# Transformer layer with state-space mixing, attention and mixture-of-experts feed-forward

A Trainium2 kernel in raw Bass, and a series of changes to it. Each change is traced through the code, then its result is given.

The kernel runs one layer in fp32 on 512 prompt tokens and 8 sample tokens, with one hand-written instruction stream per engine. The tensor engine writes its products to the eight PSUM banks, the Activation engine and VectorE empty them, Pool does the rotary products and the indirect DMAs, and the sync engine loads weights and stores results. After projections, a chunked state-space scan and attention, a router builds lists of up to 96 rows per expert block. Each block gathers its rows, turns them, forms gate, up and down products, and scatters the result, with `j` choosing between two gate, up and row buffers. Named semaphores order everything: each wait states how many increments of a producer must have been counted.

## The inputs

The reference program's inputs, by name, type and shape:

~~~text
x_prompt: float32 [1, 512, 2048]
x_sample: float32 [8, 1, 2048]
cache_k: float32 [1, 8, 1024, 8, 128]
cache_v: float32 [1, 8, 1024, 8, 128]
state_ssm_re: float32 [1, 8, 64, 64]
state_ssm_im: float32 [1, 8, 64, 64]
g_mix_norm: float32 [1, 2048]
w_in: float32 [1, 2048, 4096]
ssm_a_re: float32 [1, 64, 64]
ssm_a_im: float32 [1, 64, 64]
ssm_log_dt: float32 [1, 64]
ssm_b_re: float32 [1, 64, 64, 16]
ssm_b_im: float32 [1, 64, 64, 16]
ssm_c_re: float32 [1, 64, 16, 64]
ssm_c_im: float32 [1, 64, 16, 64]
ssm_d: float32 [1, 64, 16]
w_glu: float32 [1, 1024, 1024]
g_ssm_out: float32 [1, 1024]
g_attn_out: float32 [1, 1024]
w_out: float32 [1, 2048, 2048]
g_ffn_norm: float32 [1, 2048]
w_router_group: float32 [1, 2048, 4]
b_router_group: float32 [1, 4]
w_router_expert: float32 [1, 2048, 4, 8]
b_router_expert: float32 [1, 4, 8]
w_expert_gate: float32 [1, 32, 2048, 512]
w_expert_up: float32 [1, 32, 2048, 512]
w_expert_down: float32 [1, 32, 512, 2048]
g_final: float32 [2048]
~~~

## The kernel

This version passes the check below. Parts that the changes do not touch are left out, as marked.

~~~python
from contextlib import ExitStack
import concourse.bass as bass
from concourse import mybir
F32 = mybir.dt.float32
F16 = mybir.dt.float16
U32 = mybir.dt.uint32
ALU = mybir.AluOpType
ACT = mybir.ActivationFunctionType
X = mybir.AxisListType.X
P = 128
DM = 2048
KT_D = DM // P
SEQ, NS = 512, 8
T = SEQ + NS
HALF = T // 2
NH, DH = 8, 128
PAIRS = 32
CHUNK = 4
NCH = SEQ // CHUNK
KEYS = 256
NE, EPG, NG, FF = 32, 8, 4, 512
CAP = 96
MAXB = -(-T // CAP)
NOV = (2 * T) // CAP
NBLK = NE + NOV
LISTG = 7
EPS = 1e-6
SCALE = DH ** -0.5
MAGIC = 12582912.0
PI = 3.14159265358979
TWO_PI = (6.28125, 0.0019350051879882812, 3.019916e-07)
BIG = 4096.0
# ... lines 33 to 46 left out
def build(nc, t):
    at = layout()
    ctx = ExitStack()
    with ctx:
        arena_t = ctx.enter_context(nc.sbuf_tensor("arena", [P, at["end"]], F32))
        psum_t = ctx.enter_context(nc.psum_tensor("psum", [P, 8 * 512], F32))
        arena = arena_t[:, :]
        ps = psum_t[:, :].rearrange("p (b n) -> p b n", b=8)
        def sem(name):
            return ctx.enter_context(nc.semaphore(name))
        def view(off, n):
            return arena[:, off:off + n]
        def region(name, n, shift=0):
            return view(at[name] + shift, n)
        def dram(name, shape):
            return nc.dram_tensor(name, shape, F32, kind="Internal").ap()
# ... lines 63 to 87 left out
        NP = 1056
# ... lines 89 to 204 left out
        s_finl = [sem(f"final_loaded{j}") for j in range(2)]
        s_held = sem("pool_waited")
        s_gf = sem("g_final_loaded")
        class Cols:
            def __init__(self, base):
                self.at = base
            def __call__(self, n):
                self.at += n
                return view(self.at - n, n)
# ... lines 214 to 240 left out
        G20 = [rt(20).rearrange("p (t g) -> p t g", t=5) for _ in range(4)]
        ovt, ovt2 = (rt(NOV * NE).rearrange("p (o e) -> p o e", o=NOV) for _ in range(2))
        assert rt.at <= ms + 3 * DM
        assert col.at <= at["gmix"]
        glu_w = region("W", 4096).rearrange("p (s n) -> p s n", s=4)
        y3 = [ps[:, 2 * b, :].rearrange("p (c j) -> p c j", j=CHUNK) for b in range(2)]
        u3 = u[:, :, 0:SEQ].rearrange("p t (c j) -> p t c j", j=CHUNK)
        fx = [view(slots[0] + 6144 * b, DM) for b in range(2)]
        fy = [view(slots[0] + 6144 * b + DM, 2 * DM).rearrange("p (j n) -> p j n", j=2) for b in range(2)]
        fjunk, fg = view(slots[2], DM), view(slots[2] + DM, DM)
        fstat = stat[:, 0:10].rearrange("p (s n) -> p s n", s=2)
        TOKS = [P, P, P, P, NS]
        def pair(n):
            return ps[:, 2 * (n % 2):2 * (n % 2) + 2, 0:HALF]
        def halves(ap):
            return ap.rearrange("p (h n) -> p h n", h=2)
        def wide(ap, shape):
            return ap.to_broadcast(shape)
        def overflow_blocks(eng):
            eng.wait_ge(s_idx, NBLK // LISTG)
            return eng.value_load(ovexp_i[0:1, NOV:NOV + 1], min_val=0, max_val=NOV)
        def first(n):
            return type(n) is int and n == 0
        def blocks(eng, body):
            for j in range(2):
                body(j, j, 0)
            with eng.Fori(1, NE // 2) as it:
                for j in range(2):
                    body(it * 2 + j, j, it)
            more = overflow_blocks(eng)
            with eng.Fori(NE // 2, NBLK // 2) as it:
                for j in range(2):
                    with eng.If(it * 2 + (j - NE) < more):
                        body(it * 2 + j, j, it)
            return more
        block = ctx.enter_context(nc.Block())
        @block.sync
        def _(sp):
            for c in range(4):
                sp.dma_start(xg[:, 4 * c:4 * c + 4, :], t["x_cols"][:, 4 * c:4 * c + 4, :]).then_inc(s_x[c], 16)
                if c == 0:
                    sp.dma_start(view(0, 2 * P), t["c_mats"]).then_inc(s_const, 16)
# ... lines 283 to 285 left out
            def load_w(n, src):
                sp.dma_start(wring[:, n % 2].rearrange("p k n -> p (k n)"), src).then_inc(s_w[n % 2], 16)
# ... lines 288 to 290 left out
            sp.dma_start(braw, t["ssm_b_chan"]).then_inc(s_braw, 16)
            with sp.Fori(1, 16) as it:
                for j in range(2):
                    sp.wait_ge(s_proj, it * 2 + (j - 1))
# ... lines 295 to 309 left out
            with nc.allow_non_contiguous_dma(reason="one column per state"):
                for r in range(2):
                    sp.dma_start(t["state_out"][:, r, :, 0:1], xs[:, r, :, NCH:NCH + 1]).then_inc(s_out, 16)
                    sp.dma_start(t["state_out"][:, r, :, 1:9], xns[:, r]).then_inc(s_out, 16)
            sp.wait_ge(s_o, NH)
            for n in range(2):
# ... lines 316 to 330 left out
            for b in range(4, NS):
                sp.wait_ge(s_spv, b - 3)
                sp.dma_start(vc[:, b % 4].rearrange("p f n -> p (f n)"), t["v_cache"][b]).then_inc(s_vc[b % 4], 16)
            sp.wait_ge(s_spv, NS)
            sp.dma_start(x2, t["x_cols"]).then_inc(s_x2l, 16)
            for n in range(2, 16):
# ... lines 337 to 344 left out
            def gate_up(e, j):
                sp.dma_start(wg[j], t["w_gate"][bass.ds(e, 1)].rearrange("o (p k) n -> (o p) k n", k=16)
                             ).then_inc(s_e["g"][j], 16)
            def up(e, j):
                sp.dma_start(wu[j], t["w_up"][bass.ds(e, 1)].rearrange("o (p k) n -> (o p) k n", k=16)
                             ).then_inc(s_e["u"][j], 16)
            def down(e):
                sp.dma_start(wd, t["w_down"][bass.ds(e, 1)].rearrange("o (k p) n -> p (o k) n", k=4)
                             ).then_inc(s_e["d"][0], 16)
# ... lines 354 to 358 left out
            for i, n in enumerate(TOKS):
                sp.wait_ge(s_trev, 4 * (i + 1))
                sp.dma_start(x2_rows[P * i:P * i + n, :], x2row[0:n, :]).then_inc(s_x2st, 16)
                sp.wait_ge(s_hr, i + 1)
                sp.dma_start(h_rows[P * i:P * i + n, :], hrow[0:n, :]).then_inc(s_hst, 16)
            sp.wait_ge(s_lg, 5)
            up(1, 1)
            sp.wait_ge(s_dn, 1)
            down(1)
            def loads(e, j, it):
                sp.wait_ge(s_ga, it * 2 + (j - 1))
                gate_up(e, j)
                sp.wait_ge(s_up, it * 2 + (j - 1))
                up(e, j)
                sp.wait_ge(s_dn, it * 2 + j)
                down(e)
# ... lines 375 to 378 left out
            with sp.Fori(NE // 2, NBLK // 2) as it:
                for j in range(2):
                    with sp.If(it * 2 + (j - NE) < more):
                        e = sp.value_load(ovexp_i[0:1, bass.ds(it * 2 + (j - NE), 1)], min_val=0, max_val=NE - 1)
                        loads(e, j, it)
            sp.wait_ge(s_dn, more + NE)
            sp.wait_ge(s_sct, more * 16 + 16 * NE)
            sp.wait_ge(s_x2st, 16 * 5)
            sp.dma_start(fg, t["g_final"].to_broadcast([P, DM])).then_inc(s_gf, 16)
# ... lines 388 to 405 left out
            sp.wait_ge(s_vout, 16)
            sp.wait_ge(s_hst, 16 * 5)
        @block.tensor
        def _(pe):
# ... lines 410 to 418 left out
            def product(n, w, rhs, k0, kn, stop=True):
                for kk in range(k0, kn):
                    for h in range(2):
                        last = mm(pair(n)[:, h, :], w(kk), rhs(kk)[:, HALF * h:HALF * (h + 1)],
                                  start=(kk == 0), stop=(kk == kn - 1 and stop))
                return last
            def proj(j, count, freed):
                pe.wait_ge(s_w[j], count)
                if freed is not None:
                    pe.wait_ge(*freed)
                product(j, lambda kk: wring[:, j, kk, :], lambda kk: xg[:, kk, :], 0, 16).then_inc(s_proj, 1)
# ... lines 430 to 435 left out
            for n in range(4):
                ri, c0, bank = n // 2, 4 * (n % 2), 4 * (1 - n % 2)
                if n >= 2:
                    pe.wait_ge(s_injev, 4 * (n - 1))
                for ct in range(4):
                    for j in range(CHUNK):
                        for r in range(4):
# ... lines 443 to 445 left out
                            if ct == 3 and j == CHUNK - 1:
                                last.then_inc(s_inj, 1)
            pe.wait_ge(s_injev, 12)
            for n in range(16):
                for r in range(4):
                    last = mm(ps[:, 4 + r, NS * n:NS * (n + 1)], bw[32 * r:32 * r + 32, 0, n // 8, n % 8, :],
                              u[32 * r:32 * r + 32, n % 8, SEQ:T], start=True, stop=True)
                    if n == 15:
                        last.then_inc(s_inj, 1)
            pe.wait_ge(s_injev, 16)
            for n in (8, 9):
                proj(n % 2, 16 * (n // 2 + 1), (s_uev, n - 1))
# ... lines 458 to 460 left out
            pe.wait_ge(s_rope, 24)
            pe.wait_ge(s_injev, 20)
            for n in range(8):
                j, hh = n // 2, n % 2
# ... lines 465 to 470 left out
            def scores(a):
                h, qt = a // 4, a % 4
                if a >= 4:
                    pe.wait_ge(s_msk, a - 3)
                mm(ps[:, qt, 0:P * (qt + 1)], q[:, h, P * qt:P * (qt + 1)], k[:, h, 0:P * (qt + 1)],
                   start=True, stop=True).then_inc(s_sco, 1)
            def turn(a):
                pe.wait_ge(s_p, a + 1)
                if a >= 2:
                    pe.wait_ge(s_ptev, a - 1)
                for j in range(a % 4 + 1):
                    last = pe.transpose(ps[:, 4 + a % 2, P * j:P * (j + 1)], sc[:, a % 2, P * j:P * (j + 1)], ident)
                last.then_inc(s_pt, 1)
            def weigh(h):
                pe.wait_ge(s_ptev, 4 * h + 4)
                if h >= 2:
                    pe.wait_ge(s_oev, h - 1)
                for j in range(4):
                    last = mm(ps[:, 6 + h % 2, P * j:SEQ].rearrange("p (a n) -> p a n", n=P),
                              vrows[:, j, P * h:P * (h + 1)], pt[:, j:4, j, :], start=(j == 0), stop=(j == 3))
                last.then_inc(s_o, 1)
# ... lines 492 to 512 left out
            for ct in range(8):
                b = ct % 2
                if ct >= 2:
                    pe.wait_ge(s_z, ct - 1)
                for lag in range(CHUNK):
                    mm(y3[b][:, :, lag:CHUNK], lagk[:, ct, lag, :], u3[:, ct, :, 0:CHUNK - lag],
# ... lines 519 to 535 left out
            def sum_sq(n, squares, done, banks):
                pe.wait_ge(squares, n + 1)
                for h in range(2):
                    last = mm(ps[:, banks + h, 0:HALF], ones, glu_q[:, n % 2, HALF * h:HALF * (h + 1)],
                              start=(n == 0), stop=(n == 7))
                last.then_inc(done, 1)
# ... lines 542 to 594 left out
            for i, n in enumerate(TOKS):
# ... lines 596 to 605 left out
                last.then_inc(s_lg, 1)
            pe.wait_ge(s_rb, 1)
            for i in range(6):
                for ii in range(min(i, 4) + 1):
# ... lines 610 to 622 left out
            def turn_rows(n, j, count):
                pe.wait_ge(s_gat, n * 16 + 16)
                rows = xrow[0:CAP, :].rearrange("p (m k) -> p k m", k=16)
                for g in range(4):
                    if count is not None or g >= 2:
                        pe.wait_ge(s_xte, (0 if count is None else count) + (g - 1))
                    for m in range(5 * g, min(5 * g + 5, 16)):
                        last = pe.transpose(ps[:, g % 2, CAP * (m - 5 * g):CAP * (m - 5 * g + 1)], rows[:, m, :],
                                            ident[0:CAP, 0:CAP])
                    last.then_inc(s_xt, 1)
            def expert(n, j, it):
                pe.wait_ge(s_e["g"][j], it * 16 + 16)
                pe.wait_ge(s_xte, n * 4 + 4)
                for m in range(4):
                    for kk in range(16):
                        last = mm(ps[:, 2, CAP * m:CAP * (m + 1)], wg[j][:, kk, P * m:P * (m + 1)],
                                  xtr[:, j, kk, :], start=(kk == 0), stop=(kk == 15))
                last.then_inc(s_ga, 1)
                pe.wait_ge(s_e["u"][j], it * 16 + 16)
                for m in range(4):
                    for kk in range(16):
                        last = mm(ps[:, 3, CAP * m:CAP * (m + 1)], wu[j][:, kk, P * m:P * (m + 1)],
                                  xtr[:, j, kk, :], start=(kk == 0), stop=(kk == 15))
                last.then_inc(s_up, 1)
                turn_rows(n + 1, 1 - j, n * 4 + 4)
                pe.wait_ge(s_e["d"][0], n * 16 + 16)
                pe.wait_ge(s_ac, n + 1)
                if not first(n):
                    pe.wait_ge(s_yv, n * 4)
                for c in range(4):
                    for kk in range(4):
                        last = mm(ps[0:CAP, 4 + c, :], actt[:, kk, :], wd[:, kk, 512 * c:512 * (c + 1)],
                                  start=(kk == 0), stop=(kk == 3))
                    if c == 3:
                        last.then_inc(s_dn, 1)
                    last = None
            pe.wait_ge(s_idx, NBLK // LISTG)
            turn_rows(0, 0, None)
            blocks(pe, expert)
        @block.scalar
        def _(act):
            A = act.activation
            act.wait_ge(s_set, 1)
            act.wait_ge(s_par, 16)
            A(par[:, 2, :], par[:, 2, :], ACT.Exp).then_inc(s_lact, 1)
            act.wait_ge(s_const, 32)
            for c in range(4):
                act.wait_ge(s_x[c], 16)
                if c >= 2:
                    act.wait_ge(s_ss, c - 1)
                A(sq[:, c % 2], xg[:, 4 * c:4 * c + 4, :], ACT.Square).then_inc(s_sq, 1)
                act.wait_ge(s_sq, c + 1)
                for kk in range(4 * c, 4 * c + 4):
                    last = A(xg[:, kk, :], xg[:, kk, :], ACT.Copy, scale=gmix[:, kk:kk + 1])
                last.then_inc(s_xg, 1)
                if c == 1:
                    act.wait_ge(s_ldve, 1)
                    A(tmp[2], tmp[0], ACT.Exp).then_inc(s_lact, 1)
            act.wait_ge(s_ss, 4)
            A(halves(rstd), ps[:, 4:6, 0:HALF], ACT.Sqrt, bias=eps, scale=1.0 / DM).then_inc(s_root, 1)
            act.wait_ge(s_ldve, 2)
            A(tmp[5], tmp[4], ACT.Sin).then_inc(s_lact, 1)
            A(tmp[6], tmp[4], ACT.Sin, scale=0.5).then_inc(s_lact, 1)
            act.wait_ge(s_bw, 1)
            for n in range(4):
                ri, c0, bank = n // 2, 4 * (n % 2), 4 * (1 - n % 2)
                act.wait_ge(s_inj, 4 * (n + 1))
                for r in range(4):
                    A(xs[:, ri, 4 * c0 + r:4 * c0 + r + 13:4, 1:NCH + 1],
                      ps[:, bank + r, :].rearrange("p (c n) -> p c n", c=4), ACT.Copy).then_inc(s_injev, 1)
            act.wait_ge(s_inj, 20)
            for r in range(4):
                A(xns[:, :, r:r + 29:4, :], ps[:, 4 + r, 0:16 * NS].rearrange("p (r c n) -> p r c n", r=2, c=8),
                  ACT.Copy).then_inc(s_injev, 1)
            for m in range(24):
                act.wait_ge(s_proj, m + 9)
                if m >= 2:
                    act.wait_ge(s_rope, m - 1)
                if m == 0:
                    act.wait_ge(s_ldve, 4)
                    act.wait_ge(s_bw, 1)
                if m < 16:
                    A(halves(rope_in[0:64, m % 2, 1]), pair(m)[64:128], ACT.Copy)
                    A(halves(rope_in[64:128, m % 2, 1]), pair(m)[0:64], ACT.Copy)
                A(halves(rope_in[:, m % 2, 0]), pair(m), ACT.Copy).then_inc(s_qev, 1)
            for n in range(8):
                act.wait_ge(s_vr, n + 1)
                if n == 0:
                    act.wait_ge(s_proj, 32)
                A(vrows[:, n // 2, 512 * (n % 2):512 * (n % 2 + 1)], ps[:, 4 + n % 4, :], ACT.Copy).then_inc(s_vrev, 1)
            def exps(a):
                act.wait_ge(s_mx, a + 1)
                w = P * (a % 4 + 1)
                A(sc[:, a % 2, 0:w], sc[:, a % 2, 0:w], ACT.Exp, bias=stat[:, a:a + 1], scale=SCALE).then_inc(s_exp, 1)
            def turned(a):
                act.wait_ge(s_pt, a + 1)
                if a % 4 == 0 and a:
                    act.wait_ge(s_o, a // 4)
                qt = a % 4
                A(pt[:, qt, 0:qt + 1, :], ps[:, 4 + a % 2, 0:P * (qt + 1)].rearrange("p (j n) -> p j n", n=P),
                  ACT.Copy).then_inc(s_ptev, 1)
            def head_out(h):
                act.wait_ge(s_o, h + 1)
                A(q[:, h, 0:SEQ], ps[:, 6 + h % 2, :], ACT.Copy).then_inc(s_oev, 1)
            for a in range(4 * NH):
                exps(a)
# ... lines 729 to 740 left out
            for ct in range(8):
                act.wait_ge(s_y, ct + 1)
                A(u[:, ct, 0:SEQ], ps[:, 2 * (ct % 2), :], ACT.Gelu_apprx_tanh)
                A(u[:, ct, SEQ:T], ps[:, 2 * (ct % 2) + 1, 0:NS], ACT.Gelu_apprx_tanh).then_inc(s_z, 1)
            def squares(n, src, ready, count, freed, freed_at, done):
                act.wait_ge(ready, count)
                if freed_at > 0:
                    act.wait_ge(freed, freed_at)
                A(glu_q[:, n % 2], src[:, n, :], ACT.Square).then_inc(done, 1)
# ... lines 750 to 756 left out
            squares(7, z2, s_z2, 8, s_zss, 6, s_zsq)
            act.wait_ge(s_skey, NS)
            A(smp_key, ps[:, 6, 0:128], ACT.Copy).then_inc(s_skev, 1)
            act.wait_ge(s_smx, 1)
            A(smp_soft[0:64], smp_soft[0:64], ACT.Exp, bias=stat[0:64, 40:41], scale=SCALE).then_inc(s_sexp, 1)
            act.wait_ge(s_zss, 8)
            A(halves(rz), ps[:, 4:6, 0:HALF], ACT.Sqrt, bias=eps, scale=1.0 / (8 * P)).then_inc(s_zrt, 1)
            act.wait_ge(s_stp, 1)
            A(smp_pt, ps[:, 6, 0:128], ACT.Copy)
            A(smp_new, ps[:, 6, P:P + 64], ACT.Copy).then_inc(s_stpc, 1)
            for n in range(8):
                squares(n, q, s_so, 1, s_oss, n - 1, s_osq)
# ... lines 769 to 771 left out
            for i, n in enumerate(TOKS):
                if i:
                    act.wait_ge(s_hr, i)
                    act.wait_ge(s_x2st, 16 * i)
                    act.wait_ge(s_hst, 16 * i)
                for g in range(4):
                    act.wait_ge(s_tr, 4 * i + g + 1)
                    A(x2row[0:n, 512 * g:512 * (g + 1)], ps[0:n, 4 + g, :], ACT.Copy).then_inc(s_trev, 1)
                act.wait_ge(s_trev, 4 * i + 4)
                A(hrow[0:n, :], x2row[0:n, :], ACT.Square, accum_out=row_sum[0:n, i:i + 1]).then_inc(s_act, 1)
                act.wait_ge(s_act, i + 1)
                A(row_sum[0:n, i:i + 1], row_sum[0:n, i:i + 1], ACT.Sqrt, bias=eps[0:n], scale=1.0 / DM
                  ).then_inc(s_rss, 1)
            act.wait_ge(s_ra, 1)
            A(G20[2], G20[2], ACT.Exp).then_inc(s_ra, 1)
            act.wait_ge(s_ra, 3)
            A(S5c[5], S5c[5], ACT.Exp).then_inc(s_ra, 1)
            def rows_turned(n, j):
                for g in range(4):
                    act.wait_ge(s_xt, n * 4 + (g + 1))
                    w = min(5, 16 - 5 * g)
                    A(xtr[:, j, 5 * g:5 * g + w, :], ps[:, g % 2, 0:CAP * w].rearrange("p (k n) -> p k n", n=CAP),
                      ACT.Copy).then_inc(s_xte, 1)
            def expert(n, j, it):
                act.wait_ge(s_ga, n + 1)
                if not first(n):
                    act.wait_ge(s_ac, n)
                A(sil, ps[:, 2, 0:4 * CAP], ACT.Silu).then_inc(s_si, 1)
                rows_turned(n + 1, 1 - j)
            rows_turned(0, 0)
            more = blocks(act, expert)
            for i, n in enumerate(TOKS):
                act.wait_ge(s_fin, i + 1)
                A(fjunk[0:n], fx[i % 2][0:n], ACT.Square, accum_out=fstat[0:n, 0, i:i + 1]).then_inc(s_fq, 1)
                act.wait_ge(s_fq, i + 1)
                A(fstat[0:n, 0, i:i + 1], fstat[0:n, 0, i:i + 1], ACT.Sqrt, bias=eps[0:n], scale=1.0 / DM
                  ).then_inc(s_fr, 1)
        @block.gpsimd
        def _(pool):
            chain = [0]
            def link(ins):
                chain[0] += 1
                ins.then_inc(s_pool, 1)
                pool.wait_ge(s_pool, chain[0])
            tt = pool.tensor_tensor
            def complex_product(outs, a, b, t, negated=False):
                (ar, ai), (br, bi), (tr, ti) = a, b, t
                s1, s2 = (ALU.add, ALU.subtract) if negated else (ALU.subtract, ALU.add)
                tt(tr, ar, br, ALU.mult)
                link(tt(ti, ai, bi, ALU.mult))
                link(tt(outs[0], tr, ti, s1))
                tt(tr, ai, br, ALU.mult)
                link(tt(ti, ar, bi, ALU.mult))
                link(tt(outs[1], tr, ti, s2))
            pool.wait_ge(s_ldve, 3)
            pool.wait_ge(s_braw, 16)
            flat = [[bw[:, kk, r].rearrange("p c n -> p (c n)") for r in range(2)] for kk in range(CHUNK)]
            two = (tmp[4][:, 0:1024], tmp[5][:, 0:1024])
            complex_product(flat[0], (braw[:, 0], braw[:, 1]), (cre[:, 0:1024], cim[:, 0:1024]), two)
            for kk in range(1, CHUNK):
                complex_product(flat[kk], flat[kk - 1], (lre[:, 0:1024], lim[:, 0:1024]), two)
            tt(two[0][:, 0:1], two[0][:, 0:1], two[0][:, 0:1], ALU.mult).then_inc(s_bw, 1)
            pool.wait_ge(s_rstd, 1)
            pool.wait_ge(s_rc, 16)
            pool.wait_ge(s_bw, 1)
            tt(cosr, cos, rstd, ALU.mult)
            link(tt(sinr, sin, rstd, ALU.mult))
            for m in range(24):
                pool.wait_ge(s_qev, m + 1)
                dst = (q, k, v)[m // 8][:, m % 8, :]
                if m < 16:
                    if m == 0:
                        pool.wait_ge(s_inj, 20)
                    tt(rope_t[:, 0], rope_in[:, m % 2, 0], cosr, ALU.mult)
                    link(tt(rope_t[:, 1], rope_in[:, m % 2, 1], sinr, ALU.mult))
                    tt(dst, rope_t[:, 0], rope_t[:, 1], ALU.add).then_inc(s_rope, 1)
                    pool.wait_ge(s_rope, m + 1)
                else:
                    tt(dst, rope_in[:, m % 2, 0], rstd, ALU.mult).then_inc(s_rope, 1)
            pool.wait_ge(s_proj, 32)
            pool.wait_ge(s_rope, 24)
            pool.wait_ge(s_state, 1)
            link(pool.memset(lagk, 0.0))
            pool.wait_ge(s_c, 16 * 3)
            link(pool.tensor_scalar(cw[:, 0, 1], cw[:, 0, 1], -1.0, None, ALU.mult))
            def over(ap):
                return ap.unsqueeze(2).to_broadcast([P, PAIRS, 32])
            lam = (over(lamp[:, 0]), over(lamp[:, 1]))
            for kk in range(1, CHUNK + 1):
                complex_product((cw[:, kk, 0], cw[:, kk, 1]), (cw[:, kk - 1, 0], cw[:, kk - 1, 1]), lam, bt, True)
            tr, ti = bt
            cr, ci = over(coef[:, 0]), over(coef[:, 1])
            tt(tr, bst[:, 0], cr, ALU.mult)
            link(tt(ti, bst[:, 1], ci, ALU.mult))
            link(tt(tr, tr, ti, ALU.subtract))
            link(tt(ti, bst[:, 0], ci, ALU.mult))
            link(pool.tensor_copy(bst[:, 0], tr))
            link(tt(tr, bst[:, 1], cr, ALU.mult))
            tt(bst[:, 1], tr, ti, ALU.add).then_inc(s_cw, 1)
            pool.wait_ge(s_cw, 1)
            pool.memset(stat[:, 63:64], 0.0).then_inc(s_lagc, 1)
            def held():
                pool.sem_inc(s_held, 1)
            def gather(n, j):
                pool.wait_ge(s_ic, n + 1)
                held()
                pool.indirect_dma_start(
                    out=xrow[0:CAP, :], out_offset=None, in_=h_rows,
                    in_offset=bass.IndirectOffsetOnAxis(ap=idx_now[0:CAP, j:j + 1], axis=0),
                    bounds_check=T - 1, oob_is_err=False).then_inc(s_gat, 16)
            def expert(n, j, it):
                pool.wait_ge(s_xt, n * 4 + 4)
                gather(n + 1, 1 - j)
                pool.wait_ge(s_yv, n * 4 + 4)
                held()
                pool.indirect_dma_start(
                    out=y_rows, out_offset=bass.IndirectOffsetOnAxis(ap=idx_now[0:CAP, 2 + j:3 + j], axis=0),
                    in_=yrow[0:CAP, :], in_offset=None,
                    bounds_check=2 * T - 1, oob_is_err=False).then_inc(s_sct, 16)
            pool.wait_ge(s_z0, 1)
            pool.wait_ge(s_hst, 16 * 5)
            gather(0, 0)
            blocks(pool, expert)
        @block.vector
        def _(dve):
            tt, ts, stt = dve.tensor_tensor, dve.tensor_scalar, dve.scalar_tensor_tensor
            chain = [0]
            def link(ins):
                chain[0] += 1
                ins.then_inc(s_dve, 1)
                dve.wait_ge(s_dve, chain[0])
            dve.memset(eps, EPS).then_inc(s_set, 1)
            ar, ai, dt = par[:, 0], par[:, 1], par[:, 2]
            dve.wait_ge(s_lact, 1)
            tt(tmp[0], ar, dt, ALU.mult).then_inc(s_ldve, 1)
            link(tt(tmp[1], ai, dt, ALU.mult))
# ... lines 908 to 959 left out
            dve.wait_ge(s_bw, 1)
            dve.memset(xs[:, :, :, 0:1], 0.0).then_inc(s_scan, 1)
            dve.wait_ge(s_injev, 20)
            dve.wait_ge(s_ldve, 4)
            def column(c):
                return xs[:, :, :, bass.ds(c, 1)].rearrange("p r i o -> p r (i o)")
# ... lines 966 to 976 left out
            r1, i1 = lamp[:, 0], lamp[:, 1]
            def by_sample(ap):
                return ap.unsqueeze(2).to_broadcast([P, PAIRS, NS])
            t0, t1 = scan_s[:, 0], scan_s[:, 1]
# ... lines 981 to 986 left out
            link(tt(xns[:, 1], xns[:, 1], t1[:, 1], ALU.add))
            dve.wait_ge(s_scan, 4 * NCH + 1)
            dve.memset(stat, 0.0).then_inc(s_state, 1)
            dve.wait_ge(s_rope, 24)
            def sample(ap):
                return ap[:, :, SEQ:T].rearrange("p h b -> p b h")
            tt(prod.rearrange("p (b h) -> p b h", b=NS), sample(q), sample(k), ALU.mult).then_inc(s_samp, 1)
            dve.tensor_copy(vsamp.rearrange("p (b h) -> p b h", b=NS), sample(v)).then_inc(s_samp, 1)
            def mask(a):
                qt = a % 4
                w = P * (qt + 1)
                dve.wait_ge(s_sco, a + 1)
                if a >= 2:
                    dve.wait_ge(s_pt, a - 1)
                tt(sc[:, a % 2, 0:w], ps[:, qt, 0:w], branch_neg[:, 512 - w:512], ALU.add).then_inc(s_msk, 1)
                dve.wait_ge(s_msk, a + 1)
                link(dve.tensor_reduce(stat[:, a:a + 1], sc[:, a % 2, 0:w], X, ALU.max))
                ts(stat[:, a:a + 1], stat[:, a:a + 1], -SCALE, None, ALU.mult).then_inc(s_mx, 1)
            def weights(a):
                w = P * (a % 4 + 1)
                dve.wait_ge(s_exp, a + 1)
                link(stt(sc[:, a % 2, 0:w], sc[:, a % 2, 0:w], 1.0, branch_n[:, 512 - w:512], ALU.mult, ALU.mult,
                         accum_out=stat[:, 32 + a % 2:33 + a % 2]))
                link(dve.reciprocal(stat[:, 34 + a % 2:35 + a % 2], stat[:, 32 + a % 2:33 + a % 2]))
                ts(sc[:, a % 2, 0:w], sc[:, a % 2, 0:w], stat[:, 34 + a % 2:35 + a % 2], None, ALU.mult).then_inc(s_p, 1)
            dve.wait_ge(s_attc, 16)
            dve.wait_ge(s_state, 1)
# ... lines 1014 to 1041 left out
            dve.wait_ge(s_stpc, 1)
            dve.wait_ge(s_spv, NS)
            link(tt(smp_new, smp_new, vsamp, ALU.mult))
            link(tt(smp_new, ps[:, 7, 0:64], smp_new, ALU.add))
            dve.tensor_copy(sample(q), smp_new.rearrange("p (b h) -> p b h", b=NS)).then_inc(s_so, 1)
            dve.wait_ge(s_ort, 1)
            link(dve.reciprocal(ro, ro))
# ... lines 1049 to 1068 left out
            dve.wait_ge(s_x2st, 16 * 5)
            dve.wait_ge(s_hst, 16 * 5)
            def full(ap, n):
                return ap.unsqueeze(2).to_broadcast([P, 5, n])
            def every(ap, n):
                return ap.unsqueeze(1).to_broadcast([P, 5, n])
            def first_max(src, n, m, lower, index, hot):
                link(dve.tensor_reduce(m, src, X, ALU.max))
                link(tt(lower, src, full(m, n), ALU.is_lt))
                link(stt(lower, lower, 1000.0, every(iota_b[:, 0:n], n), ALU.mult, ALU.add))
                link(dve.tensor_reduce(index, lower, X, ALU.min))
                link(tt(hot, every(iota_b[:, 0:n], n), full(index, n), ALU.is_equal))
# ... lines 1081 to 1096 left out
            link(tt(L32[5], L32[5], full(valid, NE), ALU.mult))
            tt(m16, L32[2], L32[5], ALU.add).then_inc(s_rb, 1)
            dve.wait_ge(s_ra, 4)
            link(ts(S5c[9], ex, 1.0, None, ALU.add))
# ... lines 1101 to 1148 left out
            link(dve.tensor_copy(rv16[:, :, :, 1:2], full(S5c[17], NBLK).unsqueeze(3)))
            dve.memset(idx_g[:, NBLK:NBLK + 1], int(BIG) - 1)
            link(dve.memset(idx_s[:, NBLK:NBLK + 1], int(BIG) - 1))
            def select(g):
                if g:
                    dve.wait_ge(s_lst, g)
                tt(sel16, iota_s.unsqueeze(1).unsqueeze(1).to_broadcast([P, 5, LISTG, CAP]),
                   posblk[:, :, LISTG * g:LISTG * (g + 1)].unsqueeze(3).to_broadcast([P, 5, LISTG, CAP]),
                   ALU.is_equal).then_inc(s_sel, 1)
            def lists(g):
                dve.wait_ge(s_lst, g + 1)
                src = ps[0:CAP, 4 + g % 2, 0:2 * LISTG].rearrange("p (b c) -> p b c", c=2)
                none = E32[5][0:CAP, 0:2 * LISTG].rearrange("p (b c) -> p b c", c=2)
                link(ts(none, src, 0.0, BIG, ALU.is_equal, ALU.mult))
                stt(idx_s[0:CAP, LISTG * g:LISTG * (g + 1)].unsqueeze(2), src[:, :, 0:1], -1.0, none[:, :, 0:1],
                    ALU.add, ALU.add)
                stt(idx_g[0:CAP, LISTG * g:LISTG * (g + 1)].unsqueeze(2), src[:, :, 1:2], -1.0, none[:, :, 1:2],
                    ALU.add, ALU.add).then_inc(s_idx, 1)
                dve.wait_ge(s_idx, g + 1)
            for g in range(NBLK // LISTG):
                select(g)
                lists(g)
            def index_columns(n, j):
                dve.tensor_copy(idx_now[0:CAP, j:j + 1], idx_g[0:CAP, bass.ds(n, 1)])
                dve.tensor_copy(idx_now[0:CAP, 2 + j:3 + j], idx_s[0:CAP, bass.ds(n, 1)]).then_inc(s_ic, 1)
            dve.memset(xrow, 0.0).then_inc(s_z0, 1)
            index_columns(0, 0)
            def expert(n, j, it):
                if not first(n):
                    dve.wait_ge(s_sct, n * 16)
                index_columns(n + 1, 1 - j)
                dve.wait_ge(s_si, n + 1)
                dve.wait_ge(s_up, n + 1)
                tt(actt.rearrange("p m n -> p (m n)"), sil, ps[:, 3, 0:4 * CAP], ALU.mult).then_inc(s_ac, 1)
                dve.wait_ge(s_dn, n + 1)
                for c in range(4):
                    dve.tensor_copy(yrow[0:CAP, 512 * c:512 * (c + 1)], ps[0:CAP, 4 + c, :]).then_inc(s_yv, 1)
            blocks(dve, expert)
            dve.wait_ge(s_gf, 16)
            for i, n in enumerate(TOKS):
                b = i % 2
                dve.wait_ge(s_finl[b], 32 * (i // 2 + 1))
                for j in range(2):
                    ins = stt(fx[b][0:n], fy[b][0:n, j, :], gate_w[0:n, i, j:j + 1], fx[b][0:n], ALU.mult, ALU.add)
                    if j == 0:
# ... lines 1194 to 1198 left out
def key_positions(past):
    import numpy as np
    dist = [d for d in range(1, past + 1)
            if d <= 128 or (d % 4 == 0 and d <= 512) or (d % 16 == 0 and d <= 2048)]
    many = [(d <= 128) + (d % 4 == 0 and d <= 512) + (d % 16 == 0 and d <= 2048) for d in dist]
    assert len(dist) == KEYS
    return past - np.array(dist), np.array(many + [3], np.float32)
def constants():
    import numpy as np
    c = {}
    c["c_mats"] = np.concatenate([np.eye(P), np.ones((P, P))], 1).astype(np.float32)
# ... lines 1210 to 1222 left out
    c["c_sample"] = np.tile(key_positions(1024)[1], (64, 1)).astype(np.float32)
    tok = P * np.arange(5)[None, :] + np.arange(P)[:, None]
    c["c_router"] = np.concatenate([np.tile(np.arange(NBLK), (P, 1)), np.tile(np.arange(1, CAP + 1), (P, 1)),
                                    tok < T, np.minimum(tok, T)], 1).astype(np.float32)
    return c
def host_inputs(a):
    import numpy as np
    d = constants()
    x = np.concatenate([a["x_prompt"][0], a["x_sample"][:, 0]], 0)
    d["x_cols"] = x.T.reshape(16, P, T).transpose(1, 0, 2)
    d["w_in"] = a["w_in"][0].reshape(16, P, 32, P).transpose(2, 1, 0, 3).reshape(32, P, DM)
    d["w_glu"] = a["w_glu"][0].reshape(8, P, 8, P).transpose(2, 1, 0, 3).reshape(8, P, 1024)
    d["w_out"] = a["w_out"][0].reshape(16, P, 16, P).transpose(2, 1, 0, 3).reshape(16, P, DM)
    g, n, p = 64, 64, 16
    cols = lambda v: v.reshape(-1, P).T
    d["g_cols"] = np.concatenate([cols(a["g_mix_norm"][0]), cols(a["g_ssm_out"][0]), cols(a["g_attn_out"][0]),
                                  cols(a["g_ffn_norm"][0]), cols(a["ssm_d"][0].reshape(-1))], 1)
    par = []
    for v in (a["ssm_a_re"][0], a["ssm_a_im"][0], np.broadcast_to(a["ssm_log_dt"][0][:, None], (g, n))):
        chan = v.reshape(8, 4, 2 * n).transpose(1, 0, 2)
        chan = np.repeat(chan[:, None], 32, 1).reshape(P, 1024)
        par.append(np.concatenate([chan, v.reshape(PAIRS, 2 * n).T], 1))
    d["ssm_par"] = np.stack(par, 1)
    def chan_blocks(b):
        out = np.zeros((4, 2, p, 8, 2, n), np.float32)
        b = b.reshape(8, 4, 2, n, p)
        for s in range(2):
            out[:, s, :, :, s, :] = b[:, :, s].transpose(1, 3, 0, 2)
        return out.reshape(P, 1024)
    def state_blocks(b):
        out = np.zeros((2, n, PAIRS, 2, p), np.float32)
        b = b.reshape(PAIRS, 2, n, p)
        for s in range(2):
            out[s, :, :, s] = b[:, s].transpose(1, 0, 2)
        return out.reshape(P, PAIRS, 32)
    d["ssm_b_chan"] = np.stack([chan_blocks(a["ssm_b_re"][0]), chan_blocks(a["ssm_b_im"][0])], 1)
    d["ssm_b_state"] = np.stack([state_blocks(a["ssm_b_re"][0]), state_blocks(a["ssm_b_im"][0])], 1)
    d["ssm_c"] = np.stack([state_blocks(a["ssm_c_re"][0].transpose(0, 2, 1)),
                           state_blocks(a["ssm_c_im"][0].transpose(0, 2, 1))], 1)
    st = lambda s: s[0].reshape(NS, PAIRS, P).transpose(2, 1, 0)
    d["ssm_x0"] = np.stack([st(a["state_ssm_re"]), st(a["state_ssm_im"])], 1)
    rows = key_positions(a["cache_k"].shape[2])[0]
    ck, cv = a["cache_k"][0][:, rows], a["cache_v"][0][:, rows]
    d["k_cache"] = ck.transpose(0, 3, 2, 1).reshape(NS, P, DM)
    d["v_cache"] = cv.reshape(NS, 2, P, 1024).transpose(0, 2, 1, 3).reshape(NS, P, DM)
    wr = np.concatenate([a["w_router_group"][0], a["w_router_expert"][0].reshape(DM, NE)], 1)
    d["w_router"] = wr.reshape(16, P, 36).transpose(1, 0, 2).reshape(P, 576)
    d["b_router"] = np.concatenate([a["b_router_group"][0], a["b_router_expert"][0].reshape(-1)])[None]
    d["g_ffn"], d["g_final"] = a["g_ffn_norm"], a["g_final"][None]
    d["w_gate"], d["w_up"], d["w_down"] = a["w_expert_gate"][0], a["w_expert_up"][0], a["w_expert_down"][0]
    return {f"{k}_in": np.ascontiguousarray(v) for k, v in d.items()}
OUTS = {"y_out": (T, DM), "k_out": (P, NH, T), "v_out": (P, NH, T), "state_out": (P, 2, PAIRS, 9)}
def kernel(**inputs):
    import numpy as np
    import concourse.bacc as bacc
    from concourse.bass_utils import run_bass_kernel_spmd
    arrays = host_inputs({name: np.asarray(v) for name, v in inputs.items()})
    nc = bacc.Bacc("TRN2", target_bir_lowering=False, num_devices=1)
    t = {}
    for name, v in arrays.items():
        t[name[:-3]] = nc.dram_tensor(name, v.shape, F32, kind="ExternalInput").ap()
    for name, shape in OUTS.items():
        t[name] = nc.dram_tensor(name, shape, F32, kind="ExternalOutput").ap()
    build(nc, t)
    r = run_bass_kernel_spmd(nc, [arrays], core_ids=[0]).results[0]
    y = r["y_out"]
    kv = []
    for name in ("k_out", "v_out"):
        m = np.asarray(r[name]).transpose(2, 1, 0)
        kv.append((m[:SEQ][None, None], m[SEQ:][None, :, None]))
    states = np.asarray(r["state_out"]).transpose(3, 1, 2, 0).reshape(9, 2, 64, 64)
    return (y[:SEQ][None], y[SEQ:][:, None], kv[0][0], kv[1][0], states[0:1, 0][None], states[0:1, 1][None],
            kv[0][1], kv[1][1], states[1:, 0][None], states[1:, 1][None])
~~~

## The check

Each version is built for the chip and then run in the instruction-level simulator with its race detector on. The run must end, and the outputs must be finite and agree with the reference within bounds. A version can fail by a data race (a PSUM bank conflict among them), a semaphore race, a deadlock, NaN or inf, wrong values, a read of memory that it has not written, or a refusal by the build. The simulator fills memory that was never written with NaN and refuses most reads of bytes that still belong to an earlier tile.

## Change 1, to the kernel above

~~~diff
--- before.py
+++ after.py
@@ -841,7 +841,7 @@
                 dst = (q, k, v)[m // 8][:, m % 8, :]
                 if m < 16:
                     if m == 0:
-                        pool.wait_ge(s_inj, 20)
+                        pool.wait_ge(s_inj, 17)
                     tt(rope_t[:, 0], rope_in[:, m % 2, 0], cosr, ALU.mult)
                     link(tt(rope_t[:, 1], rope_in[:, m % 2, 1], sinr, ALU.mult))
                     tt(dst, rope_t[:, 0], rope_t[:, 1], ALU.add).then_inc(s_rope, 1)
~~~

The change lowers the `s_inj` count that Pool waits for before its first rotary product from 20 to 17. Two things are to be checked: whether every matmul that reads memory overwritten by `rope_t` or `q` is still ordered before Pool's first write, and whether the `s_qev` wait, through the Activation engine's own `s_inj` waits, supplies any ordering that the lower count no longer states.

`s_inj` reaches 16 in the tensor engine's loop over `n in range(4)`, which adds one for each `r` when `ct == 3 and j == CHUNK - 1`. The loop over `n in range(16)` adds four more, one for each `r` at `n == 15`. Matmuls complete in program order, so a count of 17 marks `r` = 0 at `n == 15`. It leaves out exactly three matmuls, `r` = 1, 2 and 3, which read `bw` and `u`.

Pool meets `pool.wait_ge(s_qev, m + 1)` first, with `m` = 0, so one increment of `s_qev` must exist before it goes on. That increment comes from `A(halves(rope_in[:, m % 2, 0]), pair(m), ACT.Copy).then_inc(s_qev, 1)`. The Activation engine runs its stream in order: `act.wait_ge(s_inj, 20)`, then the four `xns` copies, and only then the loop over `m`.

A count of one on `s_qev` therefore already means that `s_inj` stood at 20. The three remaining matmuls are complete before Pool writes `rope_t[:, 0]`, and before `dst`, which is `q[:, 0, :]`, follows it.

Verdict: it passes the check.

Result: the version passed the check.

## Change 2, to the kernel above

This one passes the check and is taken as given; a later change starts from it.

~~~diff
--- before.py
+++ after.py
@@ -794,8 +794,7 @@
                       ACT.Copy).then_inc(s_xte, 1)
             def expert(n, j, it):
                 act.wait_ge(s_ga, n + 1)
-                if not first(n):
-                    act.wait_ge(s_ac, n)
+                act.wait_ge(s_ac, n)
                 A(sil, ps[:, 2, 0:4 * CAP], ACT.Silu).then_inc(s_si, 1)
                 rows_turned(n + 1, 1 - j)
             rows_turned(0, 0)
~~~

## Change 3, on top of change 2

~~~diff
--- before.py
+++ after.py
@@ -259,12 +259,8 @@
         def overflow_blocks(eng):
             eng.wait_ge(s_idx, NBLK // LISTG)
             return eng.value_load(ovexp_i[0:1, NOV:NOV + 1], min_val=0, max_val=NOV)
-        def first(n):
-            return type(n) is int and n == 0
         def blocks(eng, body):
-            for j in range(2):
-                body(j, j, 0)
-            with eng.Fori(1, NE // 2) as it:
+            with eng.Fori(0, NE // 2) as it:
                 for j in range(2):
                     body(it * 2 + j, j, it)
             more = overflow_blocks(eng)
@@ -647,8 +643,7 @@
                 turn_rows(n + 1, 1 - j, n * 4 + 4)
                 pe.wait_ge(s_e["d"][0], n * 16 + 16)
                 pe.wait_ge(s_ac, n + 1)
-                if not first(n):
-                    pe.wait_ge(s_yv, n * 4)
+                pe.wait_ge(s_yv, n * 4 + 1)
                 for c in range(4):
                     for kk in range(4):
                         last = mm(ps[0:CAP, 4 + c, :], actt[:, kk, :], wd[:, kk, 512 * c:512 * (c + 1)],
@@ -881,7 +876,7 @@
             def expert(n, j, it):
                 pool.wait_ge(s_xt, n * 4 + 4)
                 gather(n + 1, 1 - j)
-                pool.wait_ge(s_yv, n * 4 + 4)
+                pool.wait_ge(s_yv, n * 4 + 5)
                 held()
                 pool.indirect_dma_start(
                     out=y_rows, out_offset=bass.IndirectOffsetOnAxis(ap=idx_now[0:CAP, 2 + j:3 + j], axis=0),
@@ -1171,10 +1166,11 @@
                 dve.tensor_copy(idx_now[0:CAP, j:j + 1], idx_g[0:CAP, bass.ds(n, 1)])
                 dve.tensor_copy(idx_now[0:CAP, 2 + j:3 + j], idx_s[0:CAP, bass.ds(n, 1)]).then_inc(s_ic, 1)
             dve.memset(xrow, 0.0).then_inc(s_z0, 1)
+            dve.memset(yrow, 0.0).then_inc(s_yv, 1)
+            dve.memset(sil, 0.0).then_inc(s_rb, 1)
             index_columns(0, 0)
             def expert(n, j, it):
-                if not first(n):
-                    dve.wait_ge(s_sct, n * 16)
+                dve.wait_ge(s_sct, n * 16)
                 index_columns(n + 1, 1 - j)
                 dve.wait_ge(s_si, n + 1)
                 dve.wait_ge(s_up, n + 1)
@@ -1271,18 +1267,21 @@
     d["w_gate"], d["w_up"], d["w_down"] = a["w_expert_gate"][0], a["w_expert_up"][0], a["w_expert_down"][0]
     return {f"{k}_in": np.ascontiguousarray(v) for k, v in d.items()}
 OUTS = {"y_out": (T, DM), "k_out": (P, NH, T), "v_out": (P, NH, T), "state_out": (P, 2, PAIRS, 9)}
-def kernel(**inputs):
-    import numpy as np
-    import concourse.bacc as bacc
-    from concourse.bass_utils import run_bass_kernel_spmd
-    arrays = host_inputs({name: np.asarray(v) for name, v in inputs.items()})
+def program(shapes):
+    from concourse import bacc
     nc = bacc.Bacc("TRN2", target_bir_lowering=False, num_devices=1)
     t = {}
-    for name, v in arrays.items():
-        t[name[:-3]] = nc.dram_tensor(name, v.shape, F32, kind="ExternalInput").ap()
+    for name, shape in shapes.items():
+        t[name[:-3]] = nc.dram_tensor(name, shape, F32, kind="ExternalInput").ap()
     for name, shape in OUTS.items():
         t[name] = nc.dram_tensor(name, shape, F32, kind="ExternalOutput").ap()
     build(nc, t)
+    return nc
+def kernel(**inputs):
+    import numpy as np
+    from concourse.bass_utils import run_bass_kernel_spmd
+    arrays = host_inputs({name: np.asarray(v) for name, v in inputs.items()})
+    nc = program({name: v.shape for name, v in arrays.items()})
     r = run_bass_kernel_spmd(nc, [arrays], core_ids=[0]).results[0]
     y = r["y_out"]
     kv = []
~~~

The change folds the two peeled expert blocks into the loop, adds memsets of `yrow` and `sil`, raises the `s_yv` thresholds by one, and splits out `program`. Two things are to be checked: whether every `s_yv` wait counts the `yrow` memset plus exactly the copies it needs, and whether the memsets are ordered against all other uses of `yrow`, `sil` and the memory they occupy.

`dve.memset(yrow, 0.0).then_inc(s_yv, 1)` supplies count 1 and every block adds four copies. The tensor engine's `n * 4 + 1` is the memset plus all copies of blocks 0 to `n - 1`; Pool's `n * 4 + 5` adds the four of block `n`. Copies of block `n + 1` cannot fill in, since their `s_dn` increment follows the tensor engine's wait for `4(n + 1) + 1`. The loop gives `n` = 0 to 31 once each.

When the memsets issue, VectorE has waited for every `s_lst` list and for `s_x2st` and `s_hst` at 80. The tensor engine's `turn_rows(0, 0, None)` needs `s_gat`, Activation needs `s_xt`, and Pool's gather needs `s_ic`, all raised later. The first `yrow` copies follow `s_dn`, hence `s_yv` at 1.

After the `sil` memset comes one index copy, then the copy raising `s_ic`. The increment of `s_ic` sits on a later VectorE compute instruction, and such an increment covers the engine's earlier compute instructions, so the memset has landed by the time `s_ic` is raised. From `s_ic` the chain gather, turn, `s_ga` leads to the first Silu. `pe.wait_ge(s_rb, 1)` was met earlier by the `m16` addition.

Verdict: it passes the check.

Result: the version passed the check.

## Change 4, on top of change 3

~~~diff
--- before.py
+++ after.py
@@ -865,7 +865,7 @@
             pool.wait_ge(s_cw, 1)
             pool.memset(stat[:, 63:64], 0.0).then_inc(s_lagc, 1)
             def held():
-                pool.sem_inc(s_held, 1)
+                tt(stat[:, 62:63], stat[:, 63:64], stat[:, 63:64], ALU.mult)
             def gather(n, j):
                 pool.wait_ge(s_ic, n + 1)
                 held()
~~~

The change replaces the semaphore increment in `held` with a Pool multiply that reads column 63 of `stat` and writes column 62. Two things are to be checked: whether each `indirect_dma_start` still cannot read `idx_now` or `yrow` before the preceding `s_ic` or `s_yv` wait is met, and whether the `stat` accesses are ordered against every other access to those columns.

Each `held()` follows `pool.wait_ge(s_ic, n + 1)` or `pool.wait_ge(s_yv, n * 4 + 5)`, and the indirect DMA follows `held()`. Its descriptors are generated on the Q7 cores, whose queues are strict FIFO, so they stand behind the multiply and the multiply behind the wait. The first place holds.

The multiply writes `stat[:, 62:63]` and carries no `then_inc`. `gather(0, 0)` issues it once; block 0 then calls `gather(n + 1, 1 - j)`, which issues it again on the same column. Between them Pool waits for `s_xt` at 4 and `s_ic` at 2. Those counts come from the tensor engine and VectorE, and the DMA behind `s_xt` reports its own data, not the multiply's end.

So the second write has no semaphore path from the first. The Trainium skill's page "GPSIMD Engine Reference" says that consecutive Pool instructions are no barrier between Q7 cores; the race detector is stricter and wants these two writes ordered too, although the same Q7 core makes both on each partition. A chip would not be harmed, since each Q7 core rewrites its own 16 partitions in queue order with the same product of column 63.

Verdict: it fails with a data race.

Result: the version failed with a data race.

~~~text
RaceCondition: Single-core race (core 0)
WRITE(arena) without proper synchronization with prior op WRITE(arena) which is Pool instruction #123, but this WRITE is only synchronized with Pool instructions through #122.
Prior Instruction I-5083 :  PL TensorTensor wait:S[index_column_ready]>=1 out=[dt.float32@arena_set+2319:[[52600, 128], [1, 1]]] in=[dt.float32@arena_set+2320:[[52600, 128], [1, 1]], dt.float32@arena_set+2320:[[52600, 128], [1, 1]]] op=AluOpType.mult 
Current Instruction I-5102 :  PL TensorTensor wait:S[index_column_ready]>=R[Pool_tmp_5099] out=[dt.float32@arena_set+2319:[[52600, 128], [1, 1]]] in=[dt.float32@arena_set+2320:[[52600, 128], [1, 1]], dt.float32@arena_set+2320:[[52600, 128], [1, 1]]] op=AluOpType.mult 
~~~

## Change 5, on top of change 3

~~~diff
--- before.py
+++ after.py
@@ -877,13 +877,12 @@
                 pool.wait_ge(s_xt, n * 4 + 4)
                 gather(n + 1, 1 - j)
                 pool.wait_ge(s_yv, n * 4 + 5)
-                held()
+                pool.wait_ge(s_z0, 1)
                 pool.indirect_dma_start(
                     out=y_rows, out_offset=bass.IndirectOffsetOnAxis(ap=idx_now[0:CAP, 2 + j:3 + j], axis=0),
                     in_=yrow[0:CAP, :], in_offset=None,
                     bounds_check=2 * T - 1, oob_is_err=False).then_inc(s_sct, 16)
             pool.wait_ge(s_z0, 1)
-            pool.wait_ge(s_hst, 16 * 5)
             gather(0, 0)
             blocks(pool, expert)
         @block.vector
~~~

The change replaces the `held` call before the scatter with a wait on `s_z0` and drops Pool's `s_hst` wait before the first gather. Two things are to be checked: whether the scatter still cannot read `yrow` before the `s_yv` wait is met, and whether the stores to `h_rows` are ordered before the first gather through the Vector engine's `s_hst` wait and the later `s_z0` and `s_ic` signals.

Before the scatter Pool now has `pool.wait_ge(s_yv, n * 4 + 5)` followed by `pool.wait_ge(s_z0, 1)`. `s_z0` was already at 1 when Pool passed the same wait ahead of `gather(0, 0)`, so the second wait falls through. The first still stands in Pool's stream in front of the DMA, and a DMA's waits are settled on the issuing sequencer before it is dispatched. The count is one memset, 4n earlier copies and the four of block `n`, so `yrow` is complete when the scatter reads it.

The sync engine stores `hrow` to `h_rows` five times with `.then_inc(s_hst, 16)`, which makes 80 only when all five have landed. VectorE runs `dve.wait_ge(s_hst, 16 * 5)` before its router work. Only after that does its stream reach `dve.memset(xrow, 0.0).then_inc(s_z0, 1)` and `index_columns(0, 0)`, which raises `s_ic` to 1.

Pool waits for `s_z0` at 1 and, inside `gather`, for `s_ic` at 1. Both increments lie behind VectorE's wait for 80, so the first gather finds every row of `h_rows` stored.

Verdict: it passes the check.

Result: the version passed the check.

## Change 6, on top of change 3

~~~diff
--- before.py
+++ after.py
@@ -259,8 +259,12 @@
         def overflow_blocks(eng):
             eng.wait_ge(s_idx, NBLK // LISTG)
             return eng.value_load(ovexp_i[0:1, NOV:NOV + 1], min_val=0, max_val=NOV)
+        def first(n):
+            return type(n) is int and n == 0
         def blocks(eng, body):
-            with eng.Fori(0, NE // 2) as it:
+            for j in range(2):
+                body(j, j, 0)
+            with eng.Fori(1, NE // 2) as it:
                 for j in range(2):
                     body(it * 2 + j, j, it)
             more = overflow_blocks(eng)
~~~

The change again peels the first two expert blocks out of the loop in `blocks`, restoring `first`, while the bodies keep their unconditional waits and shifted `s_yv` counts. Two things are to be checked: whether the waits on `s_yv`, `s_ac` and `s_sct` are right when `n` is a Python integer, zero included, and whether all engines run each block exactly once with the same `n`, `j` and `it`.

With `n` = 0 as a Python integer the tensor engine waits for `s_yv` at 1, which the `yrow` memset supplies, and Pool waits for 5, the memset and four copies. `act.wait_ge(s_ac, n)` and `dve.wait_ge(s_sct, n * 16)` ask for 0 and pass at once. With `n` = 1 the counts are 5, 9, 1 and 16: block 0's copies, then block 1's, block 0's multiply, and block 0's scatter. These are the values that the expression `it * 2 + j` gives on a trip with `it` = 0.

`blocks` is shared by the tensor engine, Activation, Pool and VectorE. Each now runs `body(0, 0, 0)`, `body(1, 1, 0)`, and then `it` = 1 to 15 with two blocks per trip, so `n` covers 0 to 31 once, and `it` = 0 keeps the weight waits `it * 16 + 16` at 16.

The bodies accept integers: `index_columns(0, 0)` already uses `bass.ds(n, 1)` with an integer. The overflow loop still starts at `NE // 2`, and `first` is only defined, so it alters no wait.

Verdict: it passes the check.

Result: the version passed the check.
